# A change to a kernel

A Trainium2 kernel in raw Bass. Each change is traced through the code before it is run; then its result is given, and at the end why.

## The inputs

From the reference program:

~~~python
D_MODEL = 1024
BATCH = 1
SEQ = 1024
DEPTH = 1
DEC_BATCH = 1
DEC_SEQ = 512
PAST_LEN = 128
D_S5 = D_MODEL // 2
S5_GROUP = 16
S5_GROUPS = D_S5 // S5_GROUP
S5_STATE = 64
N_DIR = 2
D_CONV = D_MODEL // 2
CONV_WIDTH = 3
N_MEM = 256
XATTN_HEADS = 4
XATTN_HEAD_DIM = D_MODEL // XATTN_HEADS
D_FF = -(-8 * D_MODEL // (3 * 256)) * 256
N_GATES = 2
D_IN = D_S5 + 3 * D_CONV + N_GATES * D_MODEL
EPS = 1e-6
DT_MIN = 1e-3
DT_MAX = 1e-1
kernel_name = "hybrid_s5_shortconv_memxattn_encoder"
~~~

The reference program's inputs, by name, type and shape:

~~~text
x_prompt: float32 [1, 1024, 1024]
x_sample: float32 [1, 512, 1024]
mem_prompt: float32 [1, 256, 1024]
mem_sample: float32 [1, 256, 1024]
norm_mix_g: float32 [1, 1024]
w_in: float32 [1, 1024, 4096]
b_gate: float32 [1, 2048]
s5_a_re: float32 [1, 2, 32, 64]
s5_a_im: float32 [1, 2, 32, 64]
s5_log_dt: float32 [1, 2, 32]
s5_b_re: float32 [1, 2, 32, 64, 16]
s5_b_im: float32 [1, 2, 32, 64, 16]
s5_c_re: float32 [1, 2, 32, 16, 64]
s5_c_im: float32 [1, 2, 32, 16, 64]
s5_d: float32 [1, 512]
w_glu_a: float32 [1, 512, 1024]
w_glu_b: float32 [1, 512, 1024]
conv_w: float32 [1, 3, 512]
w_conv_out: float32 [1, 512, 1024]
w_o: float32 [1, 1024, 1024]
norm_xattn_g: float32 [1, 1024]
norm_mem_g: float32 [1, 1024]
w_q: float32 [1, 1024, 1024]
w_kv: float32 [1, 1024, 2048]
w_xo: float32 [1, 1024, 1024]
norm_ffn_g: float32 [1, 1024]
w_gate_up: float32 [1, 1024, 5632]
w_down: float32 [1, 2816, 1024]
norm_final_g: float32 [1024]
~~~

## The kernel

This version passes the check below. Parts that the changes do not touch are left out, as marked.

~~~python
import math
import concourse.bass as bass
from concourse import mybir
F32 = mybir.dt.float32
F32R = mybir.dt.float32r
I32 = mybir.dt.int32
ALU = mybir.AluOpType
ACT = mybir.ActivationFunctionType
AX = mybir.AxisListType
P = 128
D = 1024
KT = D // P
T_PROMPT, T_SAMPLE = 1024, 512
T = T_PROMPT + T_SAMPLE
BLK = 512
NB = T // BLK
# ... lines 17 to 19 left out
DH = 512
HT = DH // P
# ... lines 22 to 25 left out
GROUPS, GP, NS = 32, 16, 64
GD = 2 * GROUPS
C = 8
NC = T // C
NCP, NCS = T_PROMPT // C, T_SAMPLE // C
SLOTS = NC + 2
SLOT_S = NCP + 1
LAGS = 2 * C - 1
NPOW = C + 1
SLOTW = 1024
RING = 6
STAGES = [("kv", 16, 1), ("u", 4, 3), ("conv", 12, 3), ("co", 4, 6), ("gate", 16, 3), ("glu", 8, 6),
          ("wo", 8, 3), ("q", 8, 3), ("xo", 16, 2)]
SLOT0, RES0 = {}, {}
# ... lines 40 to 63 left out
WROW = 20 * GP
# ... lines 65 to 67 left out
class Count:
# ... lines 69 to 75 left out
    def enter(self, i, each):
        self.base, self.each, self.raised = self.n, each, 0
        self.n = self.base + i * each
    def leave(self, times):
        assert self.raised == self.each, (self.raised, self.each)
        self.n = self.base + times * self.each
def build(nc, io, scratch):
# ... lines 83 to 89 left out
    XN = keep("XN", [2, KT, T], F32R)
# ... lines 91 to 99 left out
    convw = keep("convw", [HT, 3])
# ... lines 101 to 105 left out
    s5d = keep("s5d", [GROUPS])
# ... lines 107 to 112 left out
    def at(name, kb, shape, dt=F32):
        assert w0 + kb * K + 4 * math.prod(shape) <= nc.sbuf_usable_end, name
        return nc.alloc_sbuf_tensor_at(name, [P] + shape, dt, offset=w0 + int(kb * K))
# ... lines 116 to 127 left out
    BX, BY, CX, CY, BBX, BBY = (at(n, 36 + 2 * i, [GROUPS, GP]) for i, n in
# ... lines 129 to 132 left out
    TB = at("TB", 76, [2, 4 * NPOW * GP])
    TC = at("TC", 80.5, [2, 4 * NPOW * GP])
    TX = at("TX", 85, [4 * NPOW * GP])
    UB = at("UB", 48, [2, C, NC])
    CIN = at("CIN", 0, [HT, 2, T], F32R)
# ... lines 138 to 142 left out
    U = at("U", 48.5, [GROUPS, NC])
    VT = at("VT", 72.5, [2, 4 * P])
    LL = at("LL", 78.5, [2, 2, LAGS * GP])
    DM = at("DM", 82.5, [GROUPS, GP])
    VN = at("VN", 84.5, [2, 4, P])
    WK = at("WK", 88.5, [2, 4, P])
    BBL = at("BBL", 92.5, [2, 4, GP])
    S1, S2 = at("S1", 91, [2, GD]), at("S2", 92, [2, GD])
    TG = at("TG", 72.5, [2, BLK])
    GS = at("GS", 76.5, [T])
# ... lines 153 to 159 stand in the diff
    SQ2 = at("SQ2", 48, [2, T])
    ACC2 = at("ACC2", 82, [T])
    NT = at("NT", 88, [BLK])
    QS = at("QS", 66, [2, T])
    XR = at("XR", 66, [2, T])
    KL = at("KL", 48, [2, 2, M2])
    VL = at("VL", 56, [2, 2, 4, P])
    PB = at("PB", 64, [2, 4, NMEM])
    PT = at("PT", 72, [2, 2, BLK])
# ... lines 169 to 174 stand in the diff
    AF = low("AF", 84, [2, 2, GRP], F32R)
    RINGS = (96, 104, 112, 100, 108, 116)
    EH = [low(f"EH{n}", kb, [BLK], F32R) for n, kb in enumerate(RINGS)]
    EL = [low(f"EL{n}", kb + 2, [BLK], F32R) for n, kb in enumerate(RINGS)]
    SW = [at(f"SW{n}", 48 + 2 * n, [BLK]) for n in range(4)]
    UP1, UP2 = at("UP1", 56, [HB]), at("UP2", 57.5, [HB])
# ... lines 181 to 184 left out
    FSQ = low("FSQ", 0, [2, KT, HB])
    FACC = low("FACC", 24, [2, HB])
    ON = [low(f"ON{g}", 48 * g, [2, KT, GRP], F32R) for g in range(2)]
    SQX = at("SQX", 72, [2, GRP])
    XT1, XT4, XB22 = (at(n, 75 + 6 * i, [HT, HB]) for i, n in enumerate(("XT1", "XT4", "XB22")))
# ... lines 190 to 192 left out
    XD = nc.dram_tensor("scratch_XD", (7, 2, P, HT, HB), F32).ap()
    U_d, CO_d, G_d, V_d, W_d, BB_d, L_d, M_d, Y_d, KV_d, Q_d = (
        scratch[k] for k in ("U", "CO", "G", "V", "W", "BB", "L", "M", "Y", "KV", "Q"))
# ... lines 196 to 198 left out
    PS = [nc.alloc_psum_tensor(f"bank{i}", [P, BLK], F32) for i in range(8)]
    sem = {}
    def S(name):
        if name not in sem:
            sem[name] = nc.alloc_semaphore(name)
        return sem[name]
# ... lines 205 to 208 left out
    res, evac = S("results"), S("evacuated")
    def loop(eng, times):
        return eng.Fori(0, times)
    block = nc.Block()
    block.__enter__()
    def zcols(b):
        return slice(b * BLK + (b == 2), (b + 1) * BLK + (b == 2))
    def blk(b):
        return slice(b * BLK, (b + 1) * BLK)
    def bank(q):
# ... lines 219 to 224 stand in the diff
        return PS[6 + b % 2]
    def gcol(g, b):
        return slice(g * GRP + b * HB, g * GRP + (b + 1) * HB)
    def acol(b):
        return slice(b * HB, (b + 1) * HB)
# ... lines 230 to 236 left out
    def one(a, i):
        return a[:, i] if isinstance(i, int) else a[:, bass.ds(i, 1)].rearrange(
            {3: "p o a -> p (o a)", 4: "p o a b -> p (o a) b"}[len(a.shape)])
    def tile_of(a, i):
        return a[i] if isinstance(i, int) else a[bass.ds(i, 1)].rearrange("o p t -> p (o t)")
    @block.sync
    def _(sp):
        def weights(n, parity, i=0):
            if not (isinstance(i, int) and n + 2 * i < 2):
# ... lines 246 to 257 left out
        sp.dma_start(s5d[0:GP, :], io["s5_d"]).then_inc(S("consts_in"), 16)
# ... lines 259 to 270 left out
        def store_values(half):
            for m in range(M2 // P):
                n = KT + 4 * half + m
                sp.wait_ge(evac, n + 1)
                sp.dma_start(VV_d[4 * half:4 * half + 4, :, m, :].rearrange("e p d -> p e d"),
# ... lines 276 to 293 left out
        with loop(nc.sync, 6) as i:
            for par in range(2):
                weights(SLOT0["conv"] + par + 2, par, i)
        u_rows = U_d.rearrange("(g p) s c -> p s g c", p=GP)
        for j in range(4):
            weights(SLOT0["co"] + j + 2, j % 2)
            if j == 0:
                sp.wait_ge(S("cin_lo"), NB * HT)
# ... lines 302 to 304 left out
                for s in range(C):
                    sp.dma_start(U[GP * s:GP * (s + 1)], u_rows[:, s]).then_inc(S("u_in"), 16)
# ... lines 307 to 309 left out
        for par in range(2):
            sp.wait_ge(S(f"tables_stored{par}"), 2 * 4 * 32)
        sp.wait_ge(S("bb_stored"), 32)
        def s5a_loads(it, par):
            g = bass.ds(2 * it, 2)
# ... lines 315 to 320 left out
        def s5a(i, last=False):
            for par in range(2):
                it = 2 * i + par
                if not (last and par):
                    sp.wait_ge(S("states_bwd"), it)
                    s5a_loads(it + 1, 1 - par)
                sp.wait_ge(S("lags_staged"), it + 1)
                sp.dma_start(L_d[:, bass.ds(2 * it, 2), :], LL[0:GP, par].rearrange("p a b -> p a b")
                             ).then_inc(S(f"lags_stored{par}"), 16)
        s5a_loads(0, 0)
        with loop(nc.sync, 7) as i:
            s5a(i)
        s5a(7, last=True)
        for par in range(2):
            sp.wait_ge(S(f"lags_stored{par}"), 8 * 16)
        for s in range(C):
            sp.dma_start(M_d[GP * s:GP * (s + 1)],
                         L_d[:, :, (C - 1 - s) * GP:(C - 1 - s) * GP + P]).then_inc(S("m_stored"), 16)
        def s5b_loads(q):
            g = slice(QUAD * q, QUAD * (q + 1))
            sp.dma_start(WO[q % 2][:].rearrange("p g d c -> p g (d c)"), W_d[:, g, GP:GP + 2 * P]
# ... lines 342 to 345 left out
        s5b_loads(0)
        with loop(nc.sync, 8) as i:
            for par in range(2):
                weights(SLOT0["gate"] + par + 2, par, i)
                sp.wait_ge(S("gate_made"), 2 * NB * i + NB * (par + 1))
                sp.dma_start(tile_of(G_d, 2 * i + par), GS[:]).then_inc(S("gate_stored"), 16)
# ... lines 352 to 372 stand in the diff
                sp.wait_ge(S("merged_lo"), NB * (j - 1))
            for dst, src in ((COL, CO_d[j]), (G2L, G_d[KT + j]), (G1L, G_d[j])):
                sp.dma_start(dst[:, b], src).then_inc(S(f"glu_in{b}"), 16)
        glu_loads(0)
        for j in range(KT):
            weights(SLOT0["glu"] + j + 2, j % 2)
# ... lines 379 to 389 left out
        with loop(nc.sync, 3) as i:
# ... lines 391 to 402 left out
        def load_queries(n):
            h, b = divmod(n, NB)
            sp.dma_start(QL[:, n % 2], Q_d[2 * h:2 * h + 2, :, blk(b)].rearrange("e p t -> p e t")
                         ).then_inc(S(f"queries_in{n % 2}"), 16)
        queries(0)
        for par in range(2):
# ... lines 409 to 417 left out
        for par in range(2):
# ... lines 419 to 445 left out
        for g in range(2):
# ... lines 447 to 460 left out
            if g == 0:
                raw_load(r + G_RAWS, FFN_W, n + G_ENTRIES - 5)
                raw_load(r + G_RAWS + 1, FFN_W + 1, n + G_ENTRIES - 2)
                for m in range(4, 7):
                    sp.wait_ge(S(f"staged_out{m % 3}"), staged_count(HT - 1, m))
# ... lines 466 to 482 left out
    def _(pool):
        step = Count(S("pool_step"))
        def then(ins):
            step.up(ins)
            pool.wait_ge(step.sem, step.n)
# ... lines 488 to 492 left out
        for par in range(2):
# ... lines 494 to 497 left out
        step.up(nc.gpsimd.memset(PR[:, 0, :], 1.0))
        then(nc.gpsimd.memset(PI[:, 0, :], 0.0))
        for k in range(1, NPOW):
            tt(T1, PR[:, k - 1, :], AR, ALU.mult)
            tt(T2, PI[:, k - 1, :], AI, ALU.mult)
            tt(PR[:, k, :], T1, T2, ALU.subtract)
# ... lines 504 to 506 left out
        for out, src, n, sign, down in ((PVR, PR, C, 1.0, 0), (PVI, PI, C, plus, 0),
                                        (PWR, PR, NPOW, minus, 1), (PWI, PI, NPOW, -1.0, 1)):
            for d in range(2):
                a = src[:, 0:n, d * GROUPS:(d + 1) * GROUPS]
                then(nc.gpsimd.tensor_scalar(out[:, 0:n, d * GROUPS:(d + 1) * GROUPS],
                                             a[:, ::-1, :] if d == down else a, sign, None, ALU.mult))
        then(nc.gpsimd.tensor_scalar(LR[:], PR[:, C, :], 1.0, None, ALU.mult))
        then(nc.gpsimd.tensor_scalar(LI[:], PI[:, C, :], minus, None, ALU.mult))
        then(nc.gpsimd.tensor_scalar(CIS, CI, plus, None, ALU.mult))
        for d in range(2):
# ... lines 517 to 521 left out
            cr, ci = (a[:, d * GROUPS:(d + 1) * GROUPS].unsqueeze(2).to_broadcast([P, GROUPS, GP])
                      for a in (CR, CIS))
            bt = TX[:, 0:GROUPS * GP].rearrange("p (g q) -> p g q", q=GP)
# ... lines 525 to 529 left out
            tt(BBY[:], BBY[:], bt, ALU.subtract)
            pool.dma_start(BB_d[d], BBX[:]).then_inc(S("bb_stored"), 16)
            with loop(nc.gpsimd, 4) as i:
                step.enter(i, 8)
                for par in range(2):
                    g0 = 8 * i + 4 * par
                    made = 16 * d + 4 * i + 2 * par
                    def powers(a, n):
                        a = a[:, 0:n, bass.ds(d * GROUPS + g0, 4)]
                        return a.rearrange("p k g -> p g k").unsqueeze(3).to_broadcast([P, 4, n, GP])
                    def values(a, n):
                        return a[:, bass.ds(g0, 4), :].unsqueeze(2).to_broadcast([P, 4, n, GP])
                    def cut(a, n):
                        return a[:, 0:4 * n * GP].rearrange("p (g k q) -> p g k q", g=4, q=GP)
                    v, w = cut(TB[:, par, :], C), cut(TC[:, par, :], NPOW)
                    pool.wait_ge(S(f"tables_stored{par}"), 32 * (4 * d + i))
                    tt(v, values(BBX, C), powers(PVR, C), ALU.mult)
                    tt(cut(TX, C), values(BBY, C), powers(PVI, C), ALU.mult)
                    nc.gpsimd.tensor_tensor(v, v, cut(TX, C), ALU.add).then_inc(S("tables_made"), 1)
# ... lines 549 to 556 left out
                    pool.dma_start(W_d[:, bass.ds(g0, 4), NPOW * GP * d:NPOW * GP * (d + 1)],
                                   TC[:, par, :].rearrange("p (g c) -> p g c", g=4)
                                   ).then_inc(S(f"tables_stored{par}"), 16)
                step.leave(4)
        with loop(nc.gpsimd, 4) as i:
# ... lines 562 to 565 left out
        for a in range(HT):
# ... lines 567 to 578 left out
    def _(pe):
# ... lines 580 to 586 left out
        def xin(k, b):
            return XN[:, 0, k, blk(b)], XN[:, 1, k, blk(b)]
        def dense(q, i, each, par, tiles, ins):
            for r, (cols, b) in enumerate((t, b) for t in tiles for b in range(NB)):
# ... lines 591 to 593 left out
                last.then_inc(res, 1)
        def last_pair(name, norm):
# ... lines 596 to 600 left out
            for k in range(KT):
                for b in range(NB):
# ... lines 603 to 605 left out
                    if k == KT - 1:
                        last.then_inc(res, 1)
# ... lines 608 to 616 left out
        K4 = [list(range(HT)), list(range(HT, 2 * HT))]
        def first_pair(name, ready, norm=None):
# ... lines 619 to 621 left out
            for k in range(KT):
                pe.wait_ge(*ready(k))
                for b in range(NB):
                    last = product(bank(q + b)[:], wts(0, k), xin(k, b), k == 0, k == KT - 1)
                    if k == KT - 1:
                        last.then_inc(res, 1)
# ... lines 628 to 631 left out
            for b in range(NB):
# ... lines 633 to 635 left out
                last.then_inc(res, 1)
                if norm is not None and b == 0:
                    sums(norm, ACC2, range(2, NB))
        def first_half_pair(name, ready, ins):
# ... lines 640 to 642 left out
            for k in range(HT):
                pe.wait_ge(*ready(k))
                for n in range(2 * NB):
                    last = product(bank(q + n)[:], wts(0, n // NB * HT + k), ins(k, n % NB), k == 0, k == HT - 1)
                    if k == HT - 1:
                        last.then_inc(res, 1)
            pe.wait_ge(wlo, SLOT0[name] + 2)
            dense(q + 2 * NB, 0, 0, 1, K4, ins)
        def sums(norm, acc, blocks=range(NB)):
# ... lines 652 to 655 left out
            for b in blocks:
                if b == 2 and norm < 3:
                    pe.wait_ge(S("rms"), NB * norm + 1)
                nc.tensor.matmul(sums_bank(b)[:], ones[:], acc[:, blk(b)], start=True, stop=True
                                 ).then_inc(S("sums"), 1)
        def key(n):
# ... lines 662 to 668 left out
            last.then_inc(res, 1)
        def value(half, j):
            par = j % 2
            pe.wait_ge(wlo, KT + 4 * half + j + 1)
            for m in range(M2 // P):
                rows = slice(m * P, (m + 1) * P)
                if half == 0 and j == 0:
                    pe.wait_ge(evac, KT - 3 + m)
                for kk in range(2):
                    k, cols = 2 * j + kk, slice(kk * BLK, (kk + 1) * BLK)
                    last = product(PS[4 * half + m][:], (MN[:, 0, k, rows], MN[:, 1, k, rows]),
                                   (WHI[:, par, cols], WLO[:, par, cols]), k == 0, k == KT - 1)
            last.then_inc(res, 1)
# ... lines 682 to 698 left out
        for b in range(NB):
            nc.tensor.matmul(PS[b][:], ones[:], ACC[:, blk(b)], start=True, stop=True).then_inc(S("sums"), 1)
# ... lines 701 to 706 left out
        cin = lambda k, b: (CIN[:, k, 0, blk(b)], CIN[:, k, 1, blk(b)])
# ... lines 708 to 711 left out
        def s5a(i):
            for par in range(2):
                it = 2 * i + par
# ... lines 715 to 718 left out
                if not isinstance(i, int):
                    pe.wait_ge(S("lags_staged"), it - 1)
                for g in range(2):
                    out = PS[6 + par][0:GP, g * LAGS * GP:(g + 1) * LAGS * GP]
                    bf, bb = BBL[:, par, g], BBL[:, par, 2 + g]
                    kf, kb = WK[:, par, 2 * g], WK[:, par, 2 * g + 1]
                    z = (C - 1) * GP
                    nc.tensor.matmul(out[:, z:z + GP], bb, kb[:, z:], start=True, stop=False)
                    nc.tensor.matmul(out[:, z:z + GP], bf, kf[:, 0:GP], start=False, stop=True)
                    nc.tensor.matmul(out[:, 0:z], bb, kb[:, 0:z], start=True, stop=True)
                    last = nc.tensor.matmul(out[:, z + GP:], bf, kf[:, GP:], start=True, stop=True)
                last.then_inc(S("lags"), 1)
                pe.wait_ge(S("v_staged"), it + 1)
                if not isinstance(i, int):
                    pe.wait_ge(S("h_fwd"), 2 * (it - 1))
                    pe.wait_ge(S("h_bwd"), 2 * (it - 1))
                for g in range(2):
                    u = one(U, 2 * it + g)
                    last = nc.tensor.matmul(PS[2 + par][:, g * NC:(g + 1) * NC], VT[:, par, 2 * g * P:(2 * g + 1) * P],
                                            u, start=True, stop=True)
                last.then_inc(S("states_fwd"), 1)
                for g in range(2):
                    u = one(U, 2 * it + g)
                    out = PS[4 + par][:, g * NC:(g + 1) * NC]
# ... lines 743 to 752 left out
        pe.wait_ge(evac, RES0["glu"])
        pe.wait_ge(S("scan"), SCAN_STEPS * 5)
        def s5b(i):
            for par in range(2):
                q = 2 * i + par
                pe.wait_ge(S(f"s5b_in{par}"), 32 * (i + 1))
# ... lines 759 to 765 stand in the diff
                        o = out[:, c0:c0 + n]
                        nc.tensor.matmul(o, ML[par][:, g, :], u[:, c0:c0 + n], start=True, stop=False)
                        for d in (1, 0):
                            h = H[:, slot:slot + n, bass.ds(d * GROUPS + QUAD * q + g, 1)].rearrange("p s o -> p (s o)")
                            last = nc.tensor.matmul(o[:, ::-1] if d else o,
                                                    WO[par][:, g, d, :], h, start=False, stop=d == 0)
                    if g % 2:
                        last.then_inc(S("s5_out"), 1)
# ... lines 774 to 780 stand in the diff
        slots("wo", 3, K8, xin, first=1)
        last_pair("wo", 1)
        first_pair("q", lambda k: (S("hn_lo"), k + 1), 1)
        slots("q", 4, K8, xin, first=1)
        pe.wait_ge(evac, RES0["xo"])
        def scores(n):
# ... lines 787 to 820 left out
        def xo_part(j, b, ks):
# ... lines 822 to 825 left out
            if k == KT - 1:
                last.then_inc(res, 1)
# ... lines 828 to 864 left out
        def ffn_step(n, p, s, g, first=False, side=False):
            for j, (bk, op) in enumerate(PRODUCTS):
# ... lines 867 to 890 left out
                for a in range(HT):
                    last = product(PS[bk][:, 0:HB], factors((p + j) % RINGF, a), (XH[op][:, a, :], XL[op][:, a, :]),
                                   fresh and a == 0, a == HT - 1, not fresh)
                last.then_inc(S("products"), 1)
        def down(n, p, d):
            for m in range(4):
                pe.wait_ge(S("entry_lo"), n + m + 1)
                for k in range(2):
                    if m == 0:
                        pe.wait_ge(S("act_lo"), 4 * d + 2 * k + 2)
                    for r in range(4):
                        used = 4 * m + r - 3
                        if k == 0 and not (isinstance(d, int) and 16 * d + used <= 0):
# ... lines 904 to 953 left out
    def _(act):
        def copy(out, in_, scale=1.0):
            return nc.scalar.activation(out, in_, ACT.Copy, scale=scale)
        def hi(m, q, i=0, each=0, di=1):
            par = m % 2
            act.wait_ge(raw[par], 16 * (m // 2 + 1) + 16 * di * i)
            act.wait_ge(res, q + each * i)
            copy(WHI[:, par, :], WR[:, par, :]).then_inc(whi, 1)
# ... lines 962 to 965 left out
        def roots(norm):
            for b in range(NB):
                act.wait_ge(S("sums"), NB * norm + b + 1)
                root(RB[:, blk(b)], sums_bank(b)[:]).then_inc(S("root"), 1)
# ... lines 970 to 973 left out
        def x_tile(k):
            act.wait_ge(S(f"x_in{k % 4}"), 16 * (k // 4 + 1))
            copy(XN[:, 0, k, :], XS[k % 4][:], gains[:, 0, k:k + 1]).then_inc(S("x_hi"), 1)
# ... lines 977 to 980 left out
        copy(WHI[:, 0, :], WR[:, 0, :]).then_inc(whi, 1)
        act.wait_ge(S("gains_in"), 16)
        for k in range(KT):
            if k % 2 == 0:
                act.wait_ge(S(f"mem_in{k // 2}"), 16)
            copy(MN[:, 0, k, :], MEM[:, k, :], gains[:, 1, k:k + 1]).then_inc(S("mem_hi"), 1)
        act.wait_ge(raw[1], 16)
        copy(WHI[:, 1, :], WR[:, 1, :]).then_inc(whi, 1)
# ... lines 989 to 999 left out
        for n in range(3, 2 * KT):
# ... lines 1001 to 1003 left out
            if n == KT + 5:
                for b in range(NB):
                    act.wait_ge(S("sums"), b + 1)
                    root(RB[:, blk(b)], PS[b][:]).then_inc(S("root"), 1)
# ... lines 1008 to 1015 left out
        with loop(nc.scalar, 2) as i:
            for par in range(2):
                act.wait_ge(S(f"kv_stored{par}"), 128 * i)
            for jj in range(2):
                j = 2 * i + jj
                for part in range(3):
                    m = 3 * jj + part
                    hi(SLOT0["conv"] + m + 1, RES0["conv"] + NB * m, i, 6 * NB, 3)
                    if part == 1:
                        act.wait_ge(S("z"), NB * (jj + 1) + 2 * NB * i)
                        apart()
                        copy(XC[:], Z[:, 1:T + 2], convw[:, bass.ds(j, 1), 1:2].rearrange("p o a -> p (o a)")
                             ).then_inc(S("tap1"), 1)
                    if part == 2:
                        if jj == 1:
                            act.wait_ge(S("tables_made"), 32 * i)
                        for b in range(NB):
# ... lines 1033 to 1035 left out
                            copy(one(CIN, j)[:, 0, blk(b)], TT[:, n % 2, :]).then_inc(S("cin_hi"), 1)
        with loop(nc.scalar, 2) as i:
            for par in range(2):
                hi_pair("co", i, 6, par)
        def states_away(it, src, d, signal):
            dst = H[:, :, bass.ds(d * GROUPS + 2 * it, 2)].rearrange("p s g -> p g s")
            src = src[:, 0:2 * NC].rearrange("p (g c) -> p g c", g=2)
            for lo, n, c in ((1, NCP, 0), (SLOT_S + 1, NCS, NCP)):
                copy(dst[:, :, lo:lo + n], src[:, :, c:c + n]).then_inc(signal, 1)
        def s5a(i):
            for par in range(2):
                it = 2 * i + par
                act.wait_ge(S("v_turned"), it + 1)
                if not isinstance(i, int):
                    act.wait_ge(S("states_bwd"), it - 1)
                copy(VT[:, par, :], PS[par][:]).then_inc(S("v_staged"), 1)
                act.wait_ge(S("states_fwd"), it + 1)
                apart()
                states_away(it, PS[2 + par], 0, S("h_fwd"))
# ... lines 1055 to 1058 left out
        def gate(i):
            for par in range(2):
                hi_pair("gate", i, NB, par)
                act.wait_ge(S("gate_stored"), 32 * i + 16 * par)
                copy(bcol[:, par:par + 1], bgate[:, bass.ds(2 * i + par, 1)]).then_inc(S("bias"), 1)
                act.wait_ge(S("bias"), 2 * i + par + 1)
                for b in range(NB):
                    n = NB * par + b
                    act.wait_ge(evac, RES0["gate"] + n + 1 + 2 * NB * i)
                    nc.scalar.activation(GS[:, blk(b)], TG[:, n % 2, :], ACT.Sigmoid, bias=bcol[:, par:par + 1]
                                         ).then_inc(S("gate_made"), 1)
        for par in range(2):
# ... lines 1071 to 1095 stand in the diff
                    j = 2 * i + par
                    hi_pair(name, i, NB, par)
                    act.wait_ge(evac, RES0[name] + NB * (par + 1) + 2 * NB * i)
                    if not isinstance(i, int):
                        act.wait_ge(S("squares_added"), KT * (norm - 1) + j - 1)
                        apart()
# ... lines 1102 to 1114 left out
        def split_residual(name, norm):
            gain = gains[:, norm + 1, :]
            for k in range(KT):
                if k < KT - 1:
                    act.wait_ge(S("xn_free"), (KT - 1) * (norm - 1) + k + 1)
                else:
                    act.wait_ge(res, RES0[name] + NB * KT)
                    act.wait_ge(evac, RES0[name] + NB * KT)
                copy(XN[:, 0, k, :], HR[:, k, :], gain[:, k:k + 1]).then_inc(S("hn_hi"), 1)
# ... lines 1124 to 1133 left out
        for par in range(2):
# ... lines 1135 to 1145 left out
        for n in range(HEADS * NB):
# ... lines 1147 to 1152 left out
            copy(PT[:, n % 2, 1, :], PS[5][:]).then_inc(S("pt_staged"), 1)
            if n + 2 < HEADS * NB:
                softmax(n + 2)
            for e in range(2):
                act.wait_ge(S("att_out"), 2 * n + e + 1)
                for g, c0, c1, s0 in OPIECES[b]:
                    last = copy(ON[g][:, 0, 2 * h + e, c0:c1], PS[6 + e][:, s0:s0 + c1 - c0])
                last.then_inc(S("o_hi"), 1)
        def entry_hi(n, p, src):
            copy(EH[p][:], src).then_inc(S("entry_hi"), 1)
# ... lines 1163 to 1173 left out
        def act_hi(s, kk, b):
            act.wait_ge(S("acts"), 2 * s + b + 1)
            copy(AF[:, 0, kk, acol(b)], (UP1, UP2)[b][:]).then_inc(S("act_hi"), 1)
        def ffn_step(n, p, s, odd, rg, ru, follow, rd, ng, nu, i, fresh=False, side=None, roots=None):
            for j in range(7):
# ... lines 1179 to 1181 left out
                if j == 0:
                    if not (isinstance(s, int) and s == 0):
                        act.wait_ge(S("summed"), 5 * s - 3)
                    copy(S1T[:], PS[0][:, 0:HB]).then_inc(S("first_kept"), 1)
# ... lines 1186 to 1206 left out
                if j == 6:
                    act.wait_ge(S("summed"), 5 * s + 5)
                    if not (isinstance(s, int) and s == 0):
# ... lines 1210 to 1219 left out
        def staged_hi(a, m, f, made):
# ... lines 1221 to 1225 left out
            copy(SH[m % 3][:], SF[f][:]).then_inc(S("staged_hi"), 1)
# ... lines 1227 to 1239 left out
        def x_hi(j):
            act.wait_ge(S("x_made"), (1, 6, 7, 5, 3, 8, 4)[j])
            copy(XH[j][:], (XF[0], XF[1], XF[2], XF[3], XT1, XT4, XB22)[j][:]).then_inc(S("x_high"), 1)
        def side_square(g, k):
            if g and k == 0:
                for m in range(4, 7):
                    act.wait_ge(S(f"staged_out{m % 3}"), staged_count(HT - 1, m))
# ... lines 1247 to 1257 left out
        for j in range(XO_SLOTS):
# ... lines 1259 to 1276 left out
            if j == 15:
                act.wait_ge(res, RES0["ffn"] - 2)
# ... lines 1279 to 1282 left out
        act.wait_ge(res, RES0["ffn"])
# ... lines 1284 to 1314 left out
        for b in range(2):
# ... lines 1316 to 1320 left out
            for k in range(KT - POOL_TILES, KT):
                act.wait_ge(S("final_squares"), KT * b + k + 1)
                copy(HR[:, k, gcol(1, b)], HR[:, k, gcol(1, b)], gains[:, 4, k:k + 1]).then_inc(S("gained"), 1)
        last_root(1)
    @block.vector
    def _(dve):
        step = Count(S("vector_step"))
        def then(ins):
            step.up(ins)
            dve.wait_ge(step.sem, step.n)
        V = nc.vector
# ... lines 1332 to 1336 left out
        def lo(m, di_i=0):
            par = m % 2
            dve.wait_ge(whi, m + 1 + di_i)
            V.tensor_tensor(WLO[:, par, :], WR[:, par, :], WHI[:, par, :].bitcast(F32), ALU.subtract
                            ).then_inc(wlo, 1)
        def rest(out, full, part):
            return V.tensor_tensor(out, full, part.bitcast(F32), ALU.subtract)
# ... lines 1344 to 1349 left out
        def reciprocals(norm):
            for b in range(NB):
                dve.wait_ge(S("root"), NB * norm + b + 1)
                newton(RB[:, blk(b)], sums_bank(b)[:], NT if norm else NT0).then_inc(S("rms"), 1)
# ... lines 1354 to 1371 left out
        def parameters(part):
# ... lines 1373 to 1402 left out
            elif part == 6:
# ... lines 1404 to 1409 left out
                tt(X13, X13, X14, ALU.subtract)
# ... lines 1411 to 1418 left out
        def key_out(n):
            dve.wait_ge(res, n + 1)
# ... lines 1421 to 1423 left out
        def values_out(half):
            for m in range(M2 // P):
                n = KT + 4 * half + m
                dve.wait_ge(res, KT + 4 * (half + 1))
                if half:
                    dve.wait_ge(S(f"kv_stored{n % 2}"), 16 * (KT // 2 + 2))
                V.tensor_scalar(VVS[:, m, :], PS[4 * half + m][:], rcol[:, m:m + 1], None, ALU.mult).then_inc(evac, 1)
        def x_tile(k):
            dve.wait_ge(S("x_hi"), k + 1)
            V.scalar_tensor_tensor(out=XN[:, 1, k, :], in0=XS[k % 4][:], scalar=gains[:, 0, k:k + 1],
                                   in1=XN[:, 0, k, :].bitcast(F32), op0=ALU.mult, op1=ALU.subtract
# ... lines 1435 to 1443 left out
        for k in range(KT):
            dve.wait_ge(S("mem_hi"), k + 1)
            V.scalar_tensor_tensor(out=MN[:, 1, k, :], in0=MEM[:, k, :], scalar=gains[:, 1, k:k + 1],
                                   in1=MN[:, 0, k, :].bitcast(F32), op0=ALU.mult, op1=ALU.subtract
# ... lines 1448 to 1463 left out
        for n in range(3, 2 * KT):
# ... lines 1465 to 1471 left out
            if n == KT + 6:
                for b in range(NB):
                    dve.wait_ge(S("root"), b + 1)
                    newton(RB[:, blk(b)], PS[b][:], NT0).then_inc(S("rms"), 1)
                    dve.wait_ge(S("rms"), b + 1)
        values_out(1)
        def take(q, i=0, each=0):
            dve.wait_ge(res, q + 1 + each * i)
            return bank(q)[:]
        for par in range(2):
# ... lines 1482 to 1484 left out
        for j in range(4):
# ... lines 1486 to 1488 left out
            for b in range(NB):
                src = take(RES0["u"] + NB * j + b)
                V.tensor_tensor(UB[:, j % 2, :, b * 64:(b + 1) * 64].rearrange("p s c -> p c s"),
                                src.rearrange("p (c s) -> p c s", s=C),
                                RB[:, blk(b)].rearrange("p (c s) -> p c s", s=C), ALU.mult).then_inc(evac, 1)
# ... lines 1494 to 1496 left out
        for par in range(2):
            dve.wait_ge(S(f"u_stored{par}"), 32)
        for col in (0, T_PROMPT + 1, T + 2):
            step.up(V.memset(Z[:, col:col + 1], 0.0))
        dve.wait_ge(step.sem, step.n)
        with loop(V, 2) as i:
            step.enter(i, 2)
            for jj in range(2):
# ... lines 1505 to 1508 left out
                for b in range(NB):
                    V.tensor_tensor(XC[:, zcols(b)], take(q + b, i, each), RB[:, blk(b)], ALU.mult
                                    ).then_inc(evac, 1)
                lo(SLOT0["conv"] + 3 * jj + 2, 6 * i)
                for b in range(NB):
                    V.tensor_tensor(TT[:, b % 2, :], take(q + 3 + b, i, each), RB[:, blk(b)], ALU.mult
# ... lines 1515 to 1528 left out
                def cin_lo(b):
                    n = NB * jj + b
                    dve.wait_ge(S("cin_hi"), n + 1 + 2 * NB * i)
                    rest(one(CIN, j)[:, 1, blk(b)], TT[:, n % 2, :], one(CIN, j)[:, 0, blk(b)]
                         ).then_inc(S("cin_lo"), 1)
                for b in range(NB):
# ... lines 1535 to 1538 left out
                    V.tensor_tensor(TT[:, n % 2, :], src, RB[:, blk(b)], ALU.mult
# ... lines 1540 to 1546 left out
            step.leave(2)
        def conv_out(i):
            for par in range(2):
                lo(SLOT0["co"] + par + 1, 2 * i)
                for e in range(2):
                    dve.wait_ge(S(f"co_stored{e}"), 32 * i + 16 * par)
                    for b in range(NB):
                        V.tensor_copy(COS[:, e, blk(b)], take(RES0["co"] + 6 * par + 3 * e + b, i, 12)
                                      ).then_inc(evac, 1)
        dve.wait_ge(S("tables_made"), 32)
        for par in range(2):
            dve.wait_ge(S(f"tables_stored{par}"), 2 * 4 * 32)
        with loop(V, 2) as i:
# ... lines 1560 to 1562 left out
        tt(DM[0:GP], ident[0:GP, 0:GP].unsqueeze(1).to_broadcast([GP, GROUPS, GP]),
           s5d[0:GP, :].unsqueeze(2).to_broadcast([GP, GROUPS, GP]), ALU.mult)
        for slot in (0, SLOT_S):
            then(V.memset(H[:, slot, :], 0.0))
        def s5a(i):
            for par in range(2):
                it = 2 * i + par
                dve.wait_ge(S("lags"), it + 1)
                dve.wait_ge(S(f"lags_stored{par}"), 16 * i)
                then(V.tensor_copy(LL[0:GP, par], PS[6 + par][0:GP, 0:2 * LAGS * GP].rearrange(
                    "p (g l) -> p g l", g=2)))
                lag0 = LL[0:GP, par, :, (C - 1) * GP:C * GP]
                V.tensor_tensor(lag0, lag0, DM[0:GP, bass.ds(2 * it, 2), :], ALU.add).then_inc(S("lags_staged"), 1)
                dve.wait_ge(S("states_bwd"), it + 1)
                dst = H[:, :, bass.ds(GROUPS + 2 * it, 2)].rearrange("p s g -> p g s")
                src = PS[4 + par][:, 0:2 * NC].rearrange("p (g c) -> p g c", g=2)
# ... lines 1579 to 1581 left out
        with loop(V, 8) as i:
            step.enter(i, 2)
            s5a(i)
            step.leave(8)
# ... lines 1586 to 1588 left out
        def advance(slot, both):
# ... lines 1590 to 1595 left out
            half = P // 2
# ... lines 1597 to 1599 left out
            scan.up(V.tensor_tensor(S2[0:half, 0:n, :], seqs(H, slot, half, P), wide(LI, half, P), ALU.mult))
            scan.up(V.tensor_tensor(S2[half:P, 0:n, :], seqs(H, slot, 0, half), wide(LI, 0, half), ALU.mult))
# ... lines 1602 to 1606 left out
        def gates(i, both, slot, steps):
            for par in range(2):
                lo(SLOT0["gate"] + par + 1, 2 * i)
                for b in range(NB):
# ... lines 1611 to 1614 left out
                    V.tensor_tensor(TG[:, n % 2, :], src, RB[:, blk(b)], ALU.mult).then_inc(evac, 1)
# ... lines 1616 to 1618 left out
        with V.Fori(1, 4) as i:
            scan.enter(i - 1, 80)
            gates(i, True, 16 * i, (8, 8))
            scan.leave(3)
        with V.Fori(4, 7) as i:
            scan.enter(i - 4, 90)
            gates(i, False, 18 * i - 8, (9, 9))
            scan.leave(3)
        gates(7, False, SCAN_STEPS - 10, (10, 0))
# ... lines 1628 to 1639 stand in the diff
                lo(SLOT0["glu"] + par + 1, 2 * i)
                dve.wait_ge(S("merged_lo"), NB * par + 2 * NB * i)
                for b in range(NB):
                    V.tensor_copy(SB[:, blk(b)], take(q + b, i, 12)).then_inc(evac, 1)
                def merged_lo(b):
                    n = NB * par + b
                    dve.wait_ge(S("merged_hi"), n + 1 + 2 * NB * i)
                    rest(one(XN[:, 1], j)[:, blk(b)], SB[:, blk(b)], one(XN[:, 0], j)[:, blk(b)]
                         ).then_inc(S("merged_lo"), 1)
                for b in range(NB):
# ... lines 1650 to 1652 left out
                    V.tensor_tensor(SB[:, blk(b)], src, SB[:, blk(b)], ALU.mult).then_inc(evac, 1)
                    dve.wait_ge(evac, q + NB + b + 1 + 12 * i)
                    dve.wait_ge(S(f"glu_in{par}"), 48 * (i + 1))
                    tt(SB[:, blk(b)], SB[:, blk(b)], G1L[:, par, blk(b)], ALU.mult)
                    dve.wait_ge(S("gated_conv"), j + 1)
                    V.tensor_tensor(SB[:, blk(b)], SB[:, blk(b)], G2L[:, par, blk(b)], ALU.add
                                    ).then_inc(S("merged"), 1)
# ... lines 1660 to 1666 stand in the diff
            V.tensor_tensor(ACC2[:], ACC2[:], sq, ALU.add).then_inc(S("squares_added"), 1)
        def residual(name, norm, first):
            def pair(i):
                for par in range(2):
                    j = 2 * i + par
                    lo(SLOT0[name] + par + 1, 2 * i)
                    if first:
                        dve.wait_ge(S(f"xr_in{par}"), 16 * (i + 1))
                    for b in range(NB):
                        src = take(RES0[name] + NB * par + b, i, 2 * NB)
                        h = one(HR, j)[:, blk(b)]
                        V.tensor_tensor(h, src, XR[:, par, blk(b)] if first else h, ALU.add).then_inc(evac, 1)
                    if par or not isinstance(i, int):
# ... lines 1680 to 1684 left out
            def last(j):
                for b in range(NB):
# ... lines 1687 to 1689 left out
                    h = HR[:, j, blk(b)]
                    V.tensor_tensor(h, src, XR[:, j % 2, blk(b)] if first else h, ALU.add).then_inc(evac, 1)
            def split(k):
                dve.wait_ge(S("hn_hi"), KT * (norm - 1) + k + 1)
                V.scalar_tensor_tensor(out=XN[:, 1, k, :], in0=HR[:, k, :], scalar=gains[:, norm + 1, k:k + 1],
                                       in1=XN[:, 0, k, :].bitcast(F32), op0=ALU.mult, op1=ALU.subtract
# ... lines 1696 to 1711 left out
        def queries(i, par):
            dve.wait_ge(S(f"q_stored{par}"), 16 * i)
            for b in range(NB):
                V.tensor_tensor(QS[:, par, blk(b)], take(RES0["q"] + NB * par + b, i, 2 * NB), RB[:, blk(b)],
# ... lines 1716 to 1723 left out
        def maxima(n):
            par = n % 2
            for half in range(2):
                dve.wait_ge(S("scores"), 2 * n + half + 1)
                lts = slice(2 * half, 2 * half + 2)
                then(V.reduce_max(smx[:, par, lts], PS[2 * par + half][:].rearrange("p (l m) -> p l m", l=2), AX.X))
# ... lines 1730 to 1758 left out
        def entry_lo(n, p, src):
            dve.wait_ge(S("entry_hi"), n + 1)
            V.tensor_tensor(EL[p][:], src, EH[p][:].bitcast(F32), ALU.subtract).then_inc(S("entry_lo"), 1)
        def combine_two(s, rg, ru, i):
# ... lines 1763 to 1767 left out
            V.tensor_tensor(SW[1][:], SW[0][:], gate[:, 0:BLK], ALU.subtract).then_inc(S("combined"), 1)
        def combine_rest(s, rg, ru):
            gate, up = RAW[rg % RAWS], RAW[ru % RAWS]
            V.tensor_tensor(SW[2][:], gate[:, 0:BLK], up[:, 0:BLK], ALU.subtract).then_inc(S("combined"), 1)
            dve.wait_ge(S("combined"), 4 * s + 2)
            V.tensor_tensor(SW[3][:], gate[:, BLK:], SW[1][:], ALU.subtract).then_inc(S("combined"), 1)
# ... lines 1774 to 1863 left out
        def normed(out, half, b):
            for a in range(HT):
                last = tile_normed(out[:, a, :], half * HT + a, gcol(0, b))
# ... lines 1867 to 1895 left out
        def stage_part(a, slot):
# ... lines 1897 to 1901 left out
            if slot == 1:
                made(a, 2)
                stored(a - 1, 6)
                stage_mix(2, 1, 0, ALU.subtract)
                stored(a - 1, 3)
                stage_tile(3, HT + a, 1)
            if slot == 2:
                made(a, 4)
                stage_mix(1, 3, 1, ALU.subtract)
# ... lines 1911 to 1917 left out
            if slot == 4:
                stored(a, 1)
                made(a, 6)
                stage_tile(0, HT + a, 0)
                staged_lo(a, 2, 1)
            if slot == 5:
                made(a, 7)
                stored(a, 0)
                stage_mix(2, 0, 4, ALU.subtract)
# ... lines 1927 to 1934 left out
        for j in range(XO_SLOTS):
# ... lines 1936 to 1947 left out
            if j == 11:
                dve.wait_ge(S("x_made"), 2)
                mixed(XT1, XT4, XF[B11], ALU.subtract)
                normed(XB22, 1, 1)
            if j == 12:
                dve.wait_ge(S("x_made"), 4)
                mixed(XF[T3], XB22, XT4, ALU.subtract)
# ... lines 1955 to 1960 left out
            if j == 14:
                dve.wait_ge(S("x_made"), 7)
                mixed(XT4, XF[B21], XF[T2], ALU.subtract)
# ... lines 1964 to 1974 left out
            for b in range(2):
                dve.wait_ge(res, RES0["xo"] + 2 * j + b + 1)
# ... lines 1977 to 2040 left out
def kernel(**inputs):
# ... lines 2042 to 2054 left out
    glu = np.concatenate([tiles(a["w_glu_b"][0]), tiles(a["w_glu_a"][0])], 2)
# ... lines 2056 to 2060 left out
    stream = np.concatenate([kv, u, conv, co, g, glu, tiles(a["w_o"][0]), tiles(a["w_q"][0]),
# ... lines 2062 to 2072 left out
    half = np.where(np.arange(P) < P // 2, -1.0, 1.0)
    arrays = {
# ... lines 2075 to 2081 left out
        "convw": a["conv_w"][0].reshape(3, HT, P).transpose(2, 1, 0),
        "a_re": states(a["s5_a_re"][0]), "a_im": states(a["s5_a_im"][0]),
        "log_dt": np.repeat(a["s5_log_dt"][0].reshape(1, GD), P, 0),
        "s5_d": a["s5_d"][0].reshape(GROUPS, GP).T,
        "BX": stacked(br, bi), "BY": stacked(bi, br), "CX": stacked(cr, ci), "CY": stacked(ci, cr),
        "ones": np.ones((P, P), f), "ident": np.eye(P, dtype=f), "eps": np.full((P, 1), EPS, f),
        "sgn": np.stack([half, -half], 1).astype(f),
# ... lines 2089 to 2095 left out
    shapes = {"U": (DH, C, NC), "CO": (KT, P, T), "G": (2 * KT, P, T), "V": (P, GROUPS, 2, P),
              "W": (P, GROUPS, WROW), "BB": (2, P, GROUPS, GP), "L": (GP, GROUPS, LAGS * GP),
              "M": (P, GROUPS, P), "Y": (P, GROUPS, NC), "KV": (2 * KT, P, M2), "Q": (KT, P, T)}
# ... lines 2099 to 2103 left out
~~~

## The check

Each version is built for the chip and then run in the instruction-level simulator with its race detector on. The run must end, and the outputs must be finite and agree with the reference within bounds. A version can fail by a data race, a semaphore race, a deadlock, NaN or inf, wrong values, a read of memory that it has not written, or a refusal by the build. The simulator fills memory that was never written with NaN and refuses most reads of bytes that still belong to an earlier tile. The race detector takes semaphore waits and drains, with what follows from them, as order. Queue order serves between TensorE's matmuls and transposes, except in the row-tile case below; on another engine it does not order a compute instruction's write after an earlier compute instruction's read, whatever the distance. It also counts as data races, when nothing orders them, two engines on one PSUM bank and 32-partition quadrant, reads included; two matmuls from different row tiles of one tiling mode into one bank and quadrant; and two Pool instructions in which different Q7 cores both read or both write the same 16 partitions, the cores being counted from each operand's start partition. A wait on an engine's compute instruction covers its earlier compute instructions. Most reads of SBUF or PSUM bytes last written under another tensor's name are refused, padding included.

## Change 1, to the kernel above

~~~diff
--- before.py
+++ after.py
@@ -153,7 +153,6 @@
     WO = [at(f"WO{n}", kb, [QUAD, 2, P]) for n, kb in enumerate((82.5, 72.5))]
     ML = [at(f"ML{n}", kb, [QUAD, P]) for n, kb in enumerate((86.5, 76.5))]
     YHL = at("YHL", 0, [2, HT, T], F32R)
-    YL = at("YL", 48.5, [HT, C, NC])
     G1L, G2L, COL = at("G1L", 48, [2, T]), at("G2L", 60, [2, T]), at("COL", 72, [2, T])
     SB = at("SB", 84, [T])
     HR = at("HR", 0, [KT, T])
@@ -169,6 +168,7 @@
     QL = at("QL", 80, [2, 2, BLK])
     def low(name, kb, shape, dt=F32):
         return nc.alloc_sbuf_tensor_at(name, [P] + shape, dt, offset=base + int(kb * K))
+    YL = low("YL", 0, [HT, C, NC])
     XH = [low(f"XH{n}", 12 * n, [HT, HB], F32R) for n in range(7)]
     XL = [low(f"XL{n}", 12 * n + 6, [HT, HB], F32R) for n in range(7)]
     XF = [low(f"XF{n}", 12 * n + 6, [HT, HB]) for n in range(7)]
@@ -219,6 +219,8 @@
         return PS[(q - RES0["u"]) % RING]
     def key_bank(n):
         return PS[n % 4]
+    def y_part(low, k):
+        return YHL[:, low, k] if k else XN[:, low, KT - 1]
     def xo_bank(j, b):
         return PS[6 + b if j == XO_SLOTS - 1 else 2 * (j % 3) + b][:, 0:HB]
     def sums_bank(b):
@@ -352,21 +354,21 @@
         sp.wait_ge(S("gate_stored"), 16 * 2 * KT)
         s5b_loads(1)
         y_rows = Y_d.rearrange("(t p) g c -> g p t c", p=GP)
-        def load_y(k):
-            sp.wait_ge(S(f"y_stored{k}"), 32)
-            for g in range(P // GP):
+        def load_y(q):
+            k, half = q // 2, q % 2
+            sp.wait_ge(S(f"y_stored{k}"), 16 * (half + 1))
+            for g in range(4 * half, 4 * half + 4):
                 sp.dma_start(YL[GP * g:GP * (g + 1), k], y_rows[8 * k + g]).then_inc(S(f"y_in{k}"), 16)
         quads = GROUPS // QUAD
         for q in range(quads):
+            if q:
+                load_y(q - 1)
             sp.wait_ge(S("y_made"), 2 * (q + 1))
             g = slice(QUAD * q, QUAD * (q + 1))
             sp.dma_start(Y_d[:, g, :], U[:, g, :]).then_inc(S(f"y_stored{q // 2}"), 16)
             if q + 2 < quads:
                 s5b_loads(q + 2)
-            if q % 2 == 0 and q:
-                load_y(q // 2 - 1)
-        load_y(HT - 1)
-        sp.wait_ge(S("y_lo"), HT)
+        load_y(quads - 1)
         def glu_loads(j):
             b = j % 2
             if j >= 2:
@@ -759,7 +761,7 @@
                 for g in range(QUAD):
                     n = g // 2
                     if g % 2 == 0 and not isinstance(i, int):
-                        pe.wait_ge(S("y_made"), 2 * (q - 1) + n + 1)
+                        pe.wait_ge(S("y_made"), 2 * q + n - 3)
                     out = PS[2 * par + n][:, g % 2 * NC:(g % 2 + 1) * NC]
                     u = one(U, QUAD * q + g)
                     for c0, n, slot in ((0, NCP, 0), (NCP, NCS, SLOT_S)):
@@ -774,7 +776,7 @@
         s5b(0)
         with nc.tensor.Fori(1, 4) as i:
             s5b(i)
-        yin = lambda k, b: (YHL[:, 0, k, blk(b)], YHL[:, 1, k, blk(b)])
+        yin = lambda k, b: (y_part(0, k)[:, blk(b)], y_part(1, k)[:, blk(b)])
         first_half_pair("glu", lambda k: (S("y_lo"), k + 1), yin)
         slots("glu", 4, K4, yin, first=1)
         first_pair("wo", lambda k: (S("merged_lo"), NB * (k + 1)))
@@ -1071,25 +1073,34 @@
             act.wait_ge(S(f"lags_stored{par}"), 128)
         with loop(nc.scalar, 8) as i:
             gate(i)
+        def y_split(k):
+            act.wait_ge(S(f"y_in{k}"), 128)
+            copy(y_part(0, k).rearrange("p (c t) -> p c t", t=C), YL[:, k].rearrange("p t c -> p c t")
+                 ).then_inc(S("y_hi"), 1)
         for it in range(GROUPS // 2):
             act.wait_ge(S("s5_out"), it + 1)
             nc.scalar.activation(U[:, 2 * it:2 * it + 2, :], PS[it % 4][:, 0:2 * NC].rearrange(
                 "p (g c) -> p g c", g=2), ACT.Gelu_apprx_tanh).then_inc(S("y_made"), 1)
-        for k in range(HT):
-            act.wait_ge(S(f"y_in{k}"), 128)
-            copy(YHL[:, 0, k].rearrange("p (c t) -> p c t", t=C), YL[:, k].rearrange("p t c -> p c t")
-                 ).then_inc(S("y_hi"), 1)
-        with loop(nc.scalar, 4) as i:
+            if it == GROUPS // 4:
+                y_split(0)
+        for k in range(1, HT):
+            y_split(k)
+        def glu(i):
             for par in range(2):
                 j = 2 * i + par
                 hi_pair("glu", i, 6, par)
                 for b in range(NB):
                     act.wait_ge(evac, RES0["glu"] + 6 * par + b + 1 + 12 * i)
                     nc.scalar.activation(SB[:, blk(b)], SB[:, blk(b)], ACT.Sigmoid).then_inc(S("glu_gate"), 1)
+                if isinstance(i, int) and par:
+                    act.wait_ge(res, RES0["glu"] + 6 * KT)
                 for b in range(NB):
                     act.wait_ge(S("merged"), NB * par + b + 1 + 2 * NB * i)
                     apart()
                     copy(one(XN[:, 0], j)[:, blk(b)], SB[:, blk(b)]).then_inc(S("merged_hi"), 1)
+        with loop(nc.scalar, 3) as i:
+            glu(i)
+        glu(3)
         def residual(name, norm):
             def pair(i):
                 for par in range(2):
@@ -1628,12 +1639,11 @@
         assert scan.n == 5 * SCAN_STEPS
         for k in range(HT):
             dve.wait_ge(S("y_hi"), k + 1)
-            V.tensor_tensor(YHL[:, 1, k].rearrange("p (c t) -> p c t", t=C),
+            V.tensor_tensor(y_part(1, k).rearrange("p (c t) -> p c t", t=C),
                             YL[:, k].rearrange("p t c -> p c t"),
-                            YHL[:, 0, k].rearrange("p (c t) -> p c t", t=C).bitcast(F32), ALU.subtract
+                            y_part(0, k).rearrange("p (c t) -> p c t", t=C).bitcast(F32), ALU.subtract
                             ).then_inc(S("y_lo"), 1)
-        with loop(V, 4) as i:
-            step.enter(i, 2 * NB)
+        def glu(i):
             for par in range(2):
                 j = 2 * i + par
                 q = RES0["glu"] + 6 * par
@@ -1660,7 +1670,11 @@
                     if b:
                         merged_lo(b - 1)
                 merged_lo(NB - 1)
-            step.leave(4)
+        with loop(V, 3) as i:
+            step.enter(i, 2 * NB)
+            glu(i)
+            step.leave(3)
+        glu(3)
         def add_squares(norm, k, sq):
             dve.wait_ge(S("squares"), KT * (norm - 1) + k + 1)
             dve.wait_ge(S("squares_added"), KT * (norm - 1) + k)
~~~

### Trace

1. The hunks, in order.
- `YL` leaves the `at` region at 48.5 KiB, where `U` lies.
- `YL = low("YL", 0, [HT, C, NC])` is placed at `base`.
- `y_part(low, k)` gives `YHL[:, low, k]`, except for k = 0, which gives `XN[:, low, KT - 1]`.
- SP: `load_y` now loads half a tile per quad and waits `y_stored{k} >= 16 * (half + 1)`. It is issued one trip after the store. `sp.wait_ge(S("y_lo"), HT)` is removed.
- PE `s5b`: the `y_made` wait falls from `2 * (q - 1) + n + 1` to `2 * q + n - 3`; banks 0 to 3.
- PE `yin` reads through `y_part`.
- ACT: `y_split(0)` moves into the Gelu loop at `it == 8`. `glu(3)` is peeled and gains a wait on `res`.
- DVE: the `y_lo` split uses `y_part`.
- DVE: the glu loop becomes three trips plus `glu(3)`.

2. Sizes. NC = 1536/8 = 192. `U` is 32 × 192 × 4 = 24576 bytes, 48.5 to 72.5 KiB. `YL` is 4 × 8 × 192 × 4 = 24576 bytes. `QUAD` is left out; `out = PS[2 * par + n]` with `n = g // 2`, four PE trips of two, and 16 Gelus give QUAD = 4 and quads = 8. `G1L` covers 48 to 60 KiB, `G2L` 60 to 72, `COL` 72 to 84. `G1L` and `G2L` therefore lie over `U`. `COL[:, 0]` (72 to 78) lies over the last 512 bytes of `U`, `WO[1]` (72.5 to 76.5) and `ML[1]` (from 76.5).

3. What does `YL` overlie at `base`? The definition of `base` and the order of the `keep` tensors are left out. If `XN` starts at `base`, `YL` covers `XN[:, 0, 0:4]` (4 × 6144 bytes), and k = 0 goes to tiles 7 and 15, outside it. The last readers of `XN` before this are the gate matmuls. SP passes `gate_stored >= 16 * 2 * KT` before any `load_y`, and that follows `gate_made`, `evac` and `res`. The first merged write to `XN[:, 0, 0]` follows glu results, which need `y_lo >= 4`, so all reads of `YL` are complete. This closes on that placement.

4. SP loop by hand. q = 0: wait `y_made >= 2`, store quad 0 on `y_stored0`. q = 1: `load_y(0)` waits `y_stored0 >= 16`, with only quad 0's store issued; four loads raise `y_in0` to 64; then wait `y_made >= 4`, store quad 1. q = 2: `load_y(1)` waits `y_stored0 >= 32`, and `y_in0` reaches 128. q = 7: `load_y(6)` waits `y_stored3 >= 16`, store quad 7. After the loop `load_y(7)` waits `y_stored3 >= 32`. Can the wait for 16 be filled by the second store? The Trainium skill, DMA: Bandwidth & Descriptors, warns that two DMAs in flight on one semaphore can fill each other's count. Here the second store is issued only after the wait for 16 has passed, so the count belongs to one DMA.

5. Do the halves read the right rows? `y_rows[8 * k + g]`: `g` in this rearrange is the group axis. `load_y(2k)` reads groups 8k to 8k+3, which are quad 2k; `load_y(2k+1)` reads 8k+4 to 8k+7, quad 2k+1. Each is stored before it is read, and `y_in{k}` still ends at 128.

6. PE bank reuse. Quad q, pair n is Gelu number it = 2q + n in bank `it % 4`. The previous user is it − 4, complete at `y_made >= 2q + n - 3`. For i = 1, q = 2, n = 0: wait 1, bank 0, Gelu 0 done. For q = 7, n = 1: wait 12, bank 3, Gelu 11 done. The wait is exact. PE reads `U` groups of quad q while ACT writes groups of earlier pairs, which are disjoint. `s5b_loads(q + 2)` still follows `y_made >= 2(q + 1)`, which covers PE's reads of `WO` and `ML`.

7. Can `y_split(0)` at it = 8 block? ACT waits `y_in0 >= 128` after Gelu 8, `y_made` = 9. That needs `load_y(1)` at SP trip q = 2, which needs only `y_made >= 4` and two stores. Gelu 8 needs quad 4, loaded at the end of SP trip 2, after `y_made >= 6`. No cycle exists. The copy writes `XN[:, 0, 7]`; ACT has waited on gate `evac`, so the gate matmuls are finished. DVE writes `XN[:, 1, 7]` after `y_hi >= 1`. `H`, still read by PE, is avoided by this placement; `YHL` writes for k ≥ 1 come after Gelu 15's wait on `s5_out >= 16`.

8. The removed wait `y_lo >= HT`. It protected the bytes at 48 to 84 KiB from `glu_loads(0)`, whose body has waits only under `if j >= 2` in the printed lines. Readers of these bytes: `YL` has moved away. The stores from `U`: SP has waited `y_stored0` to `y_stored3` each to 32, so all eight are complete. ACT's Gelu writes: `y_made >= 16` at q = 7. PE's reads of `U`, `WO[1]`, `ML[1]`: covered through `s5_out` and `y_made`. `GS` and `TG`: covered by `gate_stored`. `glu_loads(1)` writes `COL[:, 1]` (78 to 84) over `WO[0]`, whose last use is quad 6, also covered. The other SP waits near `weights(SLOT0["glu"] + j + 2, ...)` are left out; nothing printed depends on the removed wait further.

9. Merged output for j = 7 overwrites `XN[:, :, 7]`, which every glu matmul reads as k = 0. ACT's `glu(3)`, par = 1, waits `res >= RES0["glu"] + 6 * KT`. The stage `("glu", 8, 6)` gives 48 results, so this is the last. Can it be met without `merged_hi` of j = 7? Results 45 to 47 reuse ring banks of results 39 to 41, evacuated in j = 6; results 42 to 44 reuse 36 to 38. All are earlier. DVE's `merged_lo` write follows `merged_hi`, so it inherits the order. PE's later read waits `merged_lo >= NB * (k + 1)`. The indices with i = 3 as an integer match the loop's fourth trip; `one` accepts an int. The body of `hi_pair` is left out.

10. DVE step count. `enter(i, 6)` sets n = base + 6i; each trip raises 6 through `tt`, one per block and par. `leave(3)` sets n = base + 18. `glu(3)` continues to base + 24, the value `leave(4)` gave before. The count agrees.

11. Names. `XN[:, :, 7]` is written and read as `XN`, F32R like `YHL`, with the same rearranges. `YL` is fully written under its own name before each read: 128 partitions per k behind `y_in{k} >= 128`. If `YL` overlies `XN` tiles 0 to 3, the merged copies rewrite them as `XN` before the wo matmuls read them. `YHL[:, :, 0]` is no longer read.

12. Weighing. No printed line gives a race, a cycle or an ambiguous count. The riskiest new accesses are the overwrite of `XN[:, 0, 7]`, closed by `act.wait_ge(res, RES0["glu"] + 6 * KT)`, and `glu_loads(0)` over `U`, closed by `load_y(quads - 1)` waiting `y_stored3 >= 32`. The remaining risk is the unprinted position of `base`. The version is expected to pass.

Verdict before the run: it passes the check (chance of passing: 80 in 100).

### Result

The version failed with a data race.

~~~text
PsumBankConflict: PSUM bank conflict (core 0): PE WRITE(bank0) and the earlier Activation READ(bank0) both use PSUM bank 0, partitions 0-31, and nothing orders them: the earlier instruction is Activation instruction #234 and engine PE is only synchronized with Activation instructions through #233.
Prior Instruction I-13462 : ACT Activation wait:S[s5_out]>=13 out=[dt.float32@U_107_set+4608:[[6144, 128], [1, 384]]] in=[dt.float32@bank0_set:[[512, 128], [1, 384]], 0, 1, 0] func=ActivationFunctionType.Gelu_apprx_tanh  update:S[y_made]++1
Current Instruction I-3693 :  PE Matmult wait:S[y_lo]>=1 out=[dt.float32@bank0_set:[[512, 128], [1, 512]]] in=[dt.float32r@XN_49_set+10752:[[24576, 128], [1, 512]], dt.float32r@WLO_52_set:[[2048, 128], [1, 128]]] start_tensor_calc=True stop_tensor_calc=False tile_size=(128, 128) tile_position=(0, 0) 
~~~

## Trying a fix

The message sets a PE write of bank 0 under `S[y_lo]>=1`, reading `XN` as k = 0 (the glu), against the Gelu waiting `s5_out >= 13`: it = 12, which reads `PS[12 % 4]`, bank 0. PE's last `y_made` wait is `2 * 7 + 1 - 3` = 12, Gelu 11. Before the change every split followed all 16 Gelus, so `y_lo >= 1` covered them. Moving `y_split(0)` to `it == GROUPS // 4` makes `y_lo >= 1` cover only Gelus 0 to 8. `first_half_pair` opens `2 * NB` = 6 ring banks in k = 0, so banks 0 to 3 all meet Gelus 12 to 15. PE needs `y_made >= 16` before that call. Delaying `y_split(0)` would undo the change; one PE wait covers all four banks.

~~~diff
--- before.py
+++ after.py
@@ -778,4 +778,5 @@
             s5b(i)
         yin = lambda k, b: (y_part(0, k)[:, blk(b)], y_part(1, k)[:, blk(b)])
+        pe.wait_ge(S("y_made"), GROUPS // 2)
         first_half_pair("glu", lambda k: (S("y_lo"), k + 1), yin)
         slots("glu", 4, K4, yin, first=1)
~~~

Sixteen Gelus each raise `y_made` by one, so the wait for 16 orders PE after the last read of banks 0 to 3. The Gelus need only `s5_out` and the split of tile 0, both supplied before any glu product, so no cycle arises. Neither a count nor a byte of space changes. The remaining risk is a second fault behind the first, in the reuse of `XN` or in the left-out lines of `hi_pair`. Chance of passing: 85 in 100.

The patched version passed the check.

The run confirms that waiting for all 16 Gelus closes the conflict; it was not run on a chip. The patch cures the fault. It gives up starting the bank-0 product beside Gelus 13 to 15; waiting bank by bank at k = 0 inside `first_half_pair`, for glu alone, with counts 13 to 16 for banks 0 to 3, should keep that overlap; this was not run, and lines 640 to 642 of that function are left out. So "PE needs `y_made >= 16` before that call" asks more than the banks require. "Delaying `y_split(0)` would undo the change" is too strong: the half-tile loads and the new place of `YL` would stay.

## Why change 1 failed

The rule comes from the Trainium skill, PSUM — Partial Sum Buffer: two engines on one bank and 32-partition quadrant need a semaphore between them, reads included, and a collision raises an error and corrupts reads. A chip could be harmed, since glu matmuls can also overwrite results not yet read.

The trace in hindsight. No step visited the PSUM banks written by `first_half_pair("glu", ...)`. Step 6 checked reuse only inside `s5b` and stated "The wait is exact." That holds within the loop, but nobody carried its last value past the loop's end.

Step 7 asked "Can `y_split(0)` at it = 8 block?" and recorded `y_made` = 9 at that point. It tested deadlock and the `XN` writes, and never asked what else `y_lo >= 1` had covered. Setting 9 and 12 against 16 would have shown the gap.

Step 12, "No printed line gives a race", is false. So is its claim that the remaining risk was the unprinted position of `base`: the fault lay in the PSUM banks, and the patched version passed with `YL` left where the change put it.

To carry over. When a producer is moved earlier in an engine's stream, list everything its semaphore used to cover, including that engine's last PSUM reads. Then check the banks that the released matmuls write against the highest count PE has waited for.
